# First output group moved onto the steady-state combine path: epilogue scaling, middle rows on GpSimd, and the setup token order

A Trainium2 kernel in Tile, reviewed for correctness before it was run.

## The reference

~~~python
import numpy as np
def setup_inputs():
    B, S, D, K = 8, 4096, 512, 8
    return {
        "x": np.random.randn(B, S, D).astype(np.float32),
        "kernel": np.random.randn(K, D, D).astype(np.float32),
    }
def reference(x, kernel):
    B, S, D = x.shape
    K = kernel.shape[0]
    out = np.zeros_like(x)
    for k in range(K):
        if k == 0:
            shifted = x
        else:
            shifted = np.concatenate([np.zeros((B, k, D), dtype=np.float32), x[:, :-k, :]], axis=1)
        out += np.matmul(shifted, kernel[k])
    return out.astype(np.float32)
import numpy as _np_drawn
_drawn = setup_inputs
def setup_inputs():
    _np_drawn.random.seed(254267279)
    return _drawn()
~~~

## The kernel before

This version passed the check below.

~~~python
from contextlib import ExitStack
import concourse.bass as bass
import concourse.tile as tile
from concourse import bass_utils, mybir
from concourse._compat import with_exitstack
from concourse.masks import make_identity
LO, HI, MID = 0, 1, 2
H1, H0, MI, PL = 0, 1, 2, 3
LEAF, EARLY = (3, 4), 6
@with_exitstack
def kernel_body(
    ctx: ExitStack,
    tc: tile.TileContext,
    x: bass.AP,
    kernel: bass.AP,
    out: bass.AP,
):
    nc = tc.nc
    B, S, D = x.shape
    K = kernel.shape[0]
    P = 128
    DC = D // P
    RUN = B * S // P
    G = S // RUN
    HEAD, STEP, R = K // 2, 12, 20
    NB = (RUN - HEAD) // STEP
    assert K == 8 and D == 512 and S % RUN == 0 and RUN == HEAD + NB * STEP
    bf = mybir.dt.bfloat16
    f32 = mybir.dt.float32
    ADD = mybir.AluOpType.add
    SUB = mybir.AluOpType.subtract
    MUL = mybir.AluOpType.mult
    PSUM = bass.MemoryType.PSUM
    xr = x.rearrange("b (g t) d -> (b g) t d", t=RUN)
    orr = out.rearrange("b (g t) d -> (b g) t d", t=RUN)
    kr = kernel.rearrange("k (c p) d -> p c k d", p=P)
    wpool = ctx.enter_context(tc.tile_pool(name="w", bufs=1))
    spool = ctx.enter_context(tc.tile_pool(name="s", bufs=1))
    ypool = ctx.enter_context(tc.tile_pool(name="y", bufs=5))
    dpool = ctx.enter_context(tc.tile_pool(name="xd", bufs=RUN // 4 - 3, space=bass.MemoryType.DRAM))
    ppool = ctx.enter_context(tc.tile_pool(name="p", bufs=1, space=PSUM))
    ctx.enter_context(tc.manual_schedule())
    W = {}
    for a in (H1, H0, MI):
        for b_ in (LO, HI, MID):
            for c_ in (LO, HI, MID):
                if a != H0 or b_ == MID or c_ != MID:
                    W[a, b_, c_] = wpool.tile([P, DC, D], bf, name=f"w{a}{b_}{c_}")
    WP = wpool.tile([P, 9 * DC, D], bf, name="w3")
    for i, bc in enumerate(((MID, HI), (MID, LO), (MID, MID), (LO, MID), (HI, MID),
                            (LO, HI), (HI, HI), (LO, LO), (HI, LO))):
        W[(PL, *bc)] = WP[:, DC * i:DC * i + DC]
    WX = wpool.tile([P, 9, D], bf, name="w4")
    W[H0, LO, MID], W[H0, HI, MID] = WX[:, 0:DC], WX[:, DC:2 * DC]
    XR = spool.tile([P, R, D], bf, name="XR")
    Z = spool.tile([P, 11, D], bf, name="Z")
    S = spool.tile([P, 5, D], bf, name="S")
    F = spool.tile([P, 4, D], bf, name="F")
    DT = spool.tile([P, D], f32, name="DT")
    ident = spool.tile([P, P], bf, name="ident")
    def wide(z):
        return z.bitcast(f32).rearrange("p (t b) d -> p t (b d)", b=2)
    H, zero = WP[:, 0:8], DT.bitcast(bf)[:, 0:D]
    xin = {0: W[MI, MID, MID], 4: W[MI, MID, HI], 8: W[MI, MID, LO]}
    last = {}
    def tt(o, a, b, op):
        last["dve"] = nc.vector.tensor_tensor(out=o, in0=a, in1=b, op=op)
    def stt(o, a, by, b, op):
        last["dve"] = nc.vector.scalar_tensor_tensor(out=o, in0=a, scalar=by, in1=b, op0=MUL, op1=op)
    def pair(k):
        return ppool.tile([P, 2, D], f32, name=f"pp{k}")
    def load(o, src):
        return nc.gpsimd.dma_start(out=o, in_=src)
    def rows(o, t, n):
        return load(o, xr[:, t:t + n, :])
    def transpose(t, src):
        o = place(t)
        nc.sync.dma_start_transpose(
            out=XR[:, o:o + 4, :].rearrange("p j (c m) -> p (j c) m", m=P),
            in_=src.rearrange("p j d -> p (j d)"))
    xd = {}
    def load_x(t):
        if t < RUN:
            xd[t] = dpool.tile([P, 4, D], bf, name="xd")
            return rows(xd[t], t, 4)
    def behind(i, k=0):
        if k > len(nodes) - 5:
            return
        tc.add_manual_dep(i.ins, last["dve"].ins.name,
                          mybir.DependencyInfo(mybir.DependencyClass.Sync, mybir.DependencyReason.DATA),
                          reason="behind")
    def transpose_x(t):
        if t < RUN:
            transpose(t, xd[t])
    def place(t):
        return (t + 4) % R
    def product(bank, comp, w, start):
        for c in range(DC):
            nc.tensor.matmul(bank, lhsT=comp[:, c * P:(c + 1) * P], rhs=w[:, c, :],
                             start=start and c == 0, stop=c == DC - 1,
                             skip_group_check=True)
    class Node:
        def __init__(self, k, t, a):
            self.k, self.t, self.a = k, t, a
            self.z, self.o = Z, 4 if a in (MI, H0) else 0
            self.leaf = k in LEAF
            self.shares = a == H0 and not self.leaf
            self.s = WX[:, 0:5] if k <= EARLY and k % 2 else S
            if k <= EARLY:
                self.A = WX[:, 5 + 2 * (k % 2):7 + 2 * (k % 2)]
            elif self.o:
                self.A = Z[:, 0:2]
            else:
                self.A = Z[:, 9:11]
            self.p = {}
    def zsum(o, t0, t1, n, op):
        done = 0
        while done < n:
            p0, p1 = place(t0 + done), place(t1 + done)
            m = min(n - done, R - p0, R - p1)
            tt(Z[:, o + done:o + done + m], XR[:, p0:p0 + m], XR[:, p1:p1 + m], op)
            done += m
    def node_z(n):
        t = n.t
        if n.a == PL:
            zsum(0, t - 3, t + 1, 7, ADD)
        elif n.a == MI:
            zsum(4, t + 1, t - 3, 7, SUB)
        elif n.a == H1:
            zsum(0, t - 7, t + 1, 7, SUB)
        else:
            zsum(7, t, t + 8, 4, SUB)
    def node_A(n):
        tt(n.A, n.z[:, n.o + 2:n.o + 4], n.z[:, n.o + 3:n.o + 5], ADD)
    def node_s(n):
        if n.shares:
            tt(n.s[:, 0:4], n.z[:, n.o + 1:n.o + 5], n.z[:, n.o + 3:n.o + 7], ADD)
        else:
            tt(n.s, n.z[:, n.o:n.o + 5], n.z[:, n.o + 2:n.o + 7], ADD)
    def node_F(n, b_):
        if n.leaf:
            return
        s, f = n.s, F[:, 2 * b_:2 * b_ + 2]
        if not n.shares:
            tt(f, s[:, 2 * b_:2 * b_ + 2], s[:, 2 * b_ + 1:2 * b_ + 3], ADD)
        elif b_ == LO:
            tt(f, s[:, 0:1].to_broadcast([P, 2, D]), s[:, 1:5:3], ADD)
        else:
            tt(f, s[:, 1:3], s[:, 2:4], ADD)
    def comps(n):
        s, a = n.s, n.A
        si, fi = ((4, 0, 1, 2, 3), (1, 0, 2, 3)) if n.shares else (range(5), range(4))
        return (n.z[:, n.o + 3], [a[:, 0], a[:, 1]], [s[:, j] for j in si], [F[:, j] for j in fi])
    def node_a1(n):
        n.q = pair(3)
        u, a, _, _ = comps(n)
        if n.leaf:
            product(n.q[:, 1], u, W[n.a, MID, MID], True)
            nc.scalar.mul(out=n.q[:, 0], in_=n.q[:, 1], mul=-1.0)
        else:
            product(n.q[:, 1], a[1], W[n.a, MID, HI], True)
            nc.scalar.copy(out=n.q[:, 0], in_=n.q[:, 1])
    def node_a0(n):
        product(n.q[:, 0], comps(n)[1][0], W[n.a, MID, LO], False)
    def node_u(n):
        u, a, _, _ = comps(n)
        if n.leaf:
            product(n.q[:, 1], a[1], W[n.a, MID, HI], False)
        else:
            product(n.q[:, 1], u, W[n.a, MID, MID], False)
    def node_seed(n, b_):
        n.p[b_] = pair((2 * n.k + b_) % 3)
        o, q = (n.p[b_], n.q) if n.leaf else (n.p[b_][:, 1], n.q[:, 1])
        if b_ == LO:
            nc.scalar.copy(out=o, in_=q)
        else:
            nc.scalar.mul(out=o, in_=q, mul=-1.0)
    def node_dts(n):
        if not n.leaf:
            nc.scalar.copy(out=DT, in_=n.q[:, 0])
    def node_v(n, b_):
        if not n.leaf:
            product(n.p[b_][:, 1], comps(n)[2][1 + 2 * b_], W[n.a, b_, MID], False)
    class Apart:
        def __init__(self, lo, hi):
            self.banks = lo, hi
        def __getitem__(self, i):
            return self.banks[i[1]][:, i[1]]
    def node_d(n, b_):
        if n.leaf:
            return
        if n.k == len(nodes) - 1 and b_ == HI:
            n.p[b_] = Apart(pair(3), n.p[b_])
        p = n.p[b_]
        if b_ == LO:
            tt(p[:, 0], DT, p[:, 1], SUB)
        else:
            stt(p[:, 0], p[:, 1], -1.0, DT, SUB)
    def node_l(n, b_, j):
        o = n.p[b_][:, j]
        if n.leaf:
            for c_ in (LO, HI):
                product(o, comps(n)[2][2 * b_ + j + c_], W[n.a, b_, c_], False)
        else:
            product(o, comps(n)[3][2 * b_ + j], W[n.a, b_, j], False)
    def store(t, y):
        nc.sync.dma_start(out=orr[:, t:t + 2, :], in_=y)
    cc, dd, yy = {}, {}, {}
    def y_tile():
        return ypool.tile([P, 2, D], f32, name="y")
    def node_e(n, b_):
        p, t = n.p[b_], n.t + 2 * b_
        first = n.k <= 4
        if n.a == PL:
            cc[b_] = y_tile()
            if first:
                nc.scalar.mul(out=cc[b_], in_=p, mul=0.5)
            else:
                nc.scalar.copy(out=cc[b_], in_=p)
                dd[b_] = y_tile()
                nc.scalar.mul(out=dd[b_], in_=cc[b_], mul=-0.5)
        elif n.a == MI:
            if first:
                dd[b_] = y_tile()
                stt(dd[b_], p, -0.5, cc[b_], ADD)
            else:
                stt(dd[b_], p, 0.5, dd[b_], ADD)
        elif n.a == H1:
            yy[b_] = yy.get(b_) or y_tile()
            if first or b_ == HI:
                tt(yy[b_], p, dd[b_], ADD if first else SUB)
                store(t, yy.pop(b_))
            else:
                tt(yy[b_][:, 0], p[:, 0], dd[b_][:, 0], SUB)
        elif n.k == len(nodes) - 1 and b_ == HI:
            for j, eng in ((HI, nc.scalar), (LO, nc.sync)):
                stt(dd[b_][:, j], dd[b_][:, j], -1.0, p[:, j], SUB)
                eng.dma_start(out=orr[:, t + 8 + j, :], in_=dd[b_][:, j])
        else:
            if first:
                tt(dd[b_], dd[b_], p, SUB)
            else:
                stt(dd[b_], dd[b_], -1.0, p, SUB)
            store(t + 8, dd[b_])
    def node_E(n):
        if n.a == H1 and n.k > 4:
            yy[LO] = yy.get(LO) or y_tile()
            nc.scalar.copy(out=yy[LO][:, 1], in_=n.p[LO][:, 1])
    def node_y(n):
        if n.a == H1 and n.k > 4:
            y = yy.pop(LO)
            behind(nc.gpsimd.tensor_tensor(out=y[:, 1], in0=y[:, 1], in1=dd[LO][:, 1], op=SUB))
            store(n.t, y)
    def middle(n, b_):
        stt(cc[b_], cc[b_], 2.0, dd[b_], SUB)
        store(n.t + 4 + 2 * b_, cc[b_])
    def middle_half(n, b_, j):
        behind(nc.gpsimd.tensor_tensor(out=cc[b_][:, j], in0=cc[b_][:, j], in1=dd[b_][:, j], op=ADD), b_ > j and n.k)
        halves[b_] = halves.get(b_, 0) + 1
        if b_ and n.k > len(nodes) - 5:
            nc.scalar.dma_start(out=orr[:, n.t + 6 + j, :], in_=cc[b_][:, j])
        elif halves[b_] % 2 == 0:
            store(n.t + 4 + 2 * b_, cc[b_])
    halves = {}
    def load_w(tap):
        n = K - 1 - tap
        load(W[n >> 2, n >> 1 & 1, n & 1], kr[:, :, tap, :])
    def terms(a, b_, c_):
        if a == MI and b_ != MID and c_ != MID:
            return W[H0, b_, c_], W[H1, b_, c_]
        if b_ == c_ == MID:
            return W[a, MID, LO], W[a, MID, HI]
        if b_ == MID:
            return W[a, HI, c_], W[a, LO, c_]
        return W[a, b_, LO], W[a, b_, HI]
    def wsum(a, b_, c_):
        p, m = terms(a, b_, c_)
        tt(W[a, b_, c_], p, m, SUB)
    def wminus(a, b_, c_):
        nc.scalar.mul(out=W[a, b_, c_], in_=terms(a, b_, c_)[1], mul=-1.0)
    def wplus(a, b_, c_):
        nc.gpsimd.dma_start(out=W[a, b_, c_], in_=terms(a, b_, c_)[0], accum_op=ADD)
    def plus(*which):
        for b_, c_ in which:
            tt(W[PL, b_, c_], W[H0, b_, c_], W[H1, b_, c_], ADD)
    bank = {}
    def fill(pw):
        for h in range(2):
            nc.tensor.matmul(pw[:, h], lhsT=zero[:, 0:P], rhs=zero, start=True, stop=True)
    def transpose_pe(name, k, src, t0, t1):
        o = pair(k).bitcast(bf).rearrange("p a (b d) -> p (a b) d", b=2)
        for t in range(t0, t1):
            for c in range(DC):
                nc.tensor.transpose(o[:, t - t0, c * P:(c + 1) * P], src[:, t, c * P:(c + 1) * P],
                                    ident)
        bank[name] = o[:, 0:t1 - t0]
    def to(z):
        return z.rearrange("p t (c m) -> p t c m", m=P)[:, :, :, 1:P]
    def prev(z):
        return z.rearrange("p t (c m) -> p t c m", m=P)[:, :, :, 0:P - 1]
    def history(eng, t, name):
        z = XR[:, place(t):place(t) + bank[name].shape[1]]
        eng(out=to(z), in_=prev(bank[name]))
        nc.vector.memset(z[:, :, 0:D:G], 0.0)
    def here(eng, t, name, a, b):
        eng(out=XR[:, place(t) + a:place(t) + b], in_=bank[name][:, a:b])
    def load_xin(t, a=0, b=4):
        rows(xin[t][:, a:b], t + a, b - a)
    XF = wide(WP[:, 8:16])
    def cast(eng, a, b):
        eng(out=xin[0][:, a:b], in_=XF[:, a:b])
    def direct(tap, t):
        n = K - 1 - tap
        product(pd[t // 2][:, t % 2], XR[:, place(t - tap)], W[n >> 2, n >> 1 & 1, n & 1], tap == 0)
    def direct_out(b_):
        y = y_tile()
        nc.scalar.copy(out=y, in_=pd[b_])
        store(2 * b_, y)
    def z_rows(n, a, b):
        zsum(a, n.t - 3 + a, n.t + 1 + a, b - a, ADD)
    def s_rows(n, a, b):
        tt(n.s[:, a:b], Z[:, a:b], Z[:, a + 2:b + 2], ADD)
    nodes = [None] + [Node(1 + 4 * k + i, HEAD + STEP * k, a) for k in range(NB)
                      for i, a in enumerate((PL, MI, H1, H0))]
    ORDER = """
        d1.1 l01.1 l00.1 s.2 a0.2 x12.0 u.2 l10.1 e1.0 s0.2 e0.1 s1.2 l11.1 v0.2 z.3 F0.2 A.3 F1.2 ga0.2
        v1.2 x20.1 dt.2 a1.3 d0.2 r0.2 l01.2 e1.1 l00.2 s.3 a0.3 u.3 gb0.2 d1.2 e0.2 l10.2 E0.2 z.4 F0.3
        r1.2 A.4 l11.2 s1.3 F1.3 s0.3 v0.3 v1.3 ya0.2 r2.2 dt.3 d0.3 a1.4 l01.3 e1.2 l00.3 s.4 gb1.2 a0.4
        d1.3 e0.3 u.4 l11.3 z.5 s0.4 F0.4 A.5 s1.4 dt.4 ga1.2 v0.4 v1.4 l10.3 d0.4 a1.5 d1.4 l00.4 l01.4
        a0.5 u.5 e0.4 F1.4 e1.3 s.5 s0.5 l10.4 dt.5 s1.5 z.6 A.6 x16.4 l11.4 F0.5 v0.5 v1.5 a1.6 d0.5 F1.5
    """.split()
    def rows_ahead(n, i):
        d = load_x(n.t + 3 * STEP + 4 * i)
        if d:
            behind(d)
    ACTS = {
        "z": node_z, "s": node_s, "A": node_A, "a1": node_a1, "a0": node_a0, "u": node_u,
        "F0": lambda n: node_F(n, 0), "F1": lambda n: node_F(n, 1),
        "s0": lambda n: node_seed(n, 0), "s1": lambda n: node_seed(n, 1), "dt": node_dts,
        "v0": lambda n: node_v(n, 0), "v1": lambda n: node_v(n, 1),
        "d0": lambda n: node_d(n, 0), "d1": lambda n: node_d(n, 1),
        "l00": lambda n: node_l(n, 0, LO), "l01": lambda n: node_l(n, 0, HI),
        "l10": lambda n: node_l(n, 1, LO), "l11": lambda n: node_l(n, 1, HI),
        "e0": lambda n: node_e(n, 0), "e1": lambda n: node_e(n, 1),
        "g0": lambda n: middle(n, 0), "g1": lambda n: middle(n, 1),
        "ga0": lambda n: middle_half(n, 0, 0), "gb0": lambda n: middle_half(n, 0, 1),
        "ga1": lambda n: middle_half(n, 1, 0), "gb1": lambda n: middle_half(n, 1, 1),
        "x12": lambda n: transpose_x(n.t + 12), "x16": lambda n: transpose_x(n.t + 16),
        "x20": lambda n: transpose_x(n.t + 20),
        "r0": lambda n: rows_ahead(n, 0), "r1": lambda n: rows_ahead(n, 1), "r2": lambda n: rows_ahead(n, 2),
        "E0": node_E, "ya0": node_y,
        "wl": lambda n: wsum(H0, LO, MID), "wh": lambda n: wsum(H0, HI, MID),
    }
    done = set()
    def do(name, k):
        if k < len(nodes) and (name, k) not in done:
            done.add((name, k))
            ACTS[name](nodes[k])
    PE_T = {"x0": (2, xin[0], 0, 4), "h4": (3, H, 4, 8), "h3": (2, H, 1, 4), "x4": (3, xin[4], 0, 4),
            "x8": (2, xin[8], 0, 2), "x9": (2, xin[8], 2, 4)}
    BITS = (LO, HI, MID)
    FIRST = {
        "zero": lambda: nc.vector.memset(zero, 0.0),
        "X0": lambda: nc.sync.dma_start(out=XF, in_=xr[:, 0:4, :]),
        "k2": lambda: cast(nc.vector.tensor_copy, 2, 4), "k0": lambda: cast(nc.scalar.copy, 0, 2),
        "id": lambda: make_identity(nc, ident),
        "H4": lambda: rows(H[:, 4:8], RUN - 4, 4), "H3": lambda: rows(H[:, 1:4], RUN - 7, 3),
        "X4": lambda: load_xin(4), "X8": lambda: load_xin(8, 0, 2), "X9": lambda: load_xin(8, 2, 4),
        "ch4": lambda: history(nc.scalar.copy, -4, "h4"), "ch3": lambda: history(nc.scalar.copy, -7, "h3"),
    }
    PARTS = {
        "za": lambda n: z_rows(n, 0, 5), "zb": lambda n: z_rows(n, 5, 7),
        "sa": lambda n: s_rows(n, 0, 3), "sb": lambda n: s_rows(n, 3, 5),
    }
    SETUP = """
        zero X0 k2 id f2 f3 f2 f3 f2 f3 f2 H4 k0 tx0 w0 w4 f3 f3 cx0a th4 cx0b f2 ch4 D01 D00 D02 D03 D42 f2
        w1 D40 D11 D13 s211 w5 w3 s210 D10 w7 D53 p310 s212 p311 p300 s312 H3 w6 D12 D41 s020 D30 D43 D33 w2
        X4 D51 D31 s120 s320 th3 X8 D73 s200 ch3 D63 s121 p301 D32 D62 D52 D50 D21 s201 tx4 s321 tx8 D70
        cx4a s202 s302 s221 X9 D20 cx8a s322 D71 cx4b f3 za.1 A.1 L12 tx9 D23 cx9a sa.1 D60 zb.1 a1.1 L16
        s021 sb.1 D61 f2 u.1 z.2 a0.1 F1.1 A.2 out0 dt.1 D72 s0.1 s1.1 s220 F0.1 L20 L24 L28 L32 L36 D22
        v0.1 d0.1 s222 a1.2 s.2 v1.1 out1 l01.1 l00.1 d1.1 e0.1 u.2 a0.2 T12 l10.1 z.3 T20 l11.1 s1.2 s022
        s0.2 v0.2 dt.2 F0.2 A.3 d0.2 a1.3 F1.2 v1.2 l01.2 l00.2 a0.3 u.3 e1.1 d1.2 s0.3 s122 s.3 e0.2 l11.2
        z.4 T16 l10.2 l00.3 s1.3 a1.4 A.4 l01.3 u.4 e1.2 B48 s.4 z.5 l11.3 g0.3 g1.4 s002 a0.4 s012 T24 e0.3
        s0.4 A.5 l10.3 e1.3 l01.4 s1.4 l00.4 B40 a1.5 l10.4 B44 s.5 u.5 e0.4 s1.5 s0.5 l11.4 z.6 F0.5 A.6
        a0.5 dt.5 e1.4 v0.5 v1.5 a1.6 d0.5 d1.5
    """.split()
    def act(token):
        name, _, k = token.partition(".")
        if token in FIRST:
            FIRST[token]()
        elif k:
            if name in PARTS:
                done.add((name[0], int(k)))
                PARTS[name](nodes[int(k)])
            else:
                do(name, int(k))
        elif name.startswith("out"):
            direct_out(int(name[3:]))
        elif name[0] == "f":
            fill(pair(int(name[1:])))
        elif name[0] == "w":
            load_w(int(name[1:]))
        elif name[0] == "T":
            transpose_x(int(name[1:]))
        elif name[0] == "L":
            load_x(int(name[1:]))
        elif name[0] == "B":
            behind(load_x(int(name[1:])))
        elif name[0] == "t":
            p = PE_T[name[1:]]
            transpose_pe(name[1:], *p)
        elif name[0] == "c":
            t, h = int(name[2:3]), name[3:]
            lo = 0 if h == "a" else 2
            src = "x" + str(t)
            here(nc.scalar.copy, {0: 0, 4: 4, 8: 8, 9: 10}[t], src, lo, lo + 2)
        elif name[0] == "D":
            direct(int(name[1]), int(name[2]))
        elif name[0] in "sp":
            a, b_, c_ = (int(i) for i in name[1:])
            if name[0] == "p":
                plus((b_, c_))
            else:
                wsum(a, b_, c_)
    pd = {0: pair(0), 1: pair(1)}
    done |= {(name, k) for name in ("F0", "F1", "dt", "v0", "v1", "d0", "d1") for k in LEAF}
    for token in SETUP:
        act(token)
    done |= {(name, k) for name in ("ga0", "gb0", "ga1", "gb1", "x12", "x16", "x20")
             for k in (1, 2, 3, 4)}
    LATE = {(0, "F1.4"): [("wl", 8)], (1, "s.2"): [("wh", 8)]}
    for m in range(NB):
        for token in ORDER:
            name, i = token.split(".")
            if m or name[0] != "r":
                do(name, 4 * m + int(i) + 1)
            for late in LATE.pop((m, token), ()):
                do(*late)
    assert not LATE
_INS = ['x', 'kernel']
_OUTS = [((8, 4096, 512), 'float32')]
def kernel(**inputs):
    import numpy as _np
    import concourse.bacc as _bacc
    import concourse.tile as _tile
    from concourse import mybir as _mybir
    from concourse.bass_utils import run_bass_kernel_spmd as _run
    nc = _bacc.Bacc("TRN2", target_bir_lowering=False, num_devices=1)
    arrays, args = {}, []
    for name in _INS:
        a = _np.ascontiguousarray(inputs[name])
        if a.dtype.kind in "iu":
            a = a.astype(_np.int64)
        arrays[f"in_{name}_dram"] = a
        args.append(nc.dram_tensor(f"in_{name}_dram", a.shape, _mybir.dt.from_np(a.dtype), kind="ExternalInput").ap())
    for i, (shape, dtype) in enumerate(_OUTS):
        dt = _mybir.dt.from_np(_np.dtype(dtype))
        args.append(nc.dram_tensor(f"out_{i}_dram", shape, dt, kind="ExternalOutput").ap())
    with _tile.TileContext(nc) as tc:
        kernel_body(tc, *args)
    r = _run(nc, [arrays], core_ids=[0])
    got = tuple(r.results[0][f"out_{i}_dram"] for i in range(len(_OUTS)))
    return got[0]
~~~

## The change

The prologue used its own arithmetic for the first twelve-row group: a halved `cc`, a positive `dd`, and a fused `middle` on VectorE. The change removes that special case. Every group now copies the PL product to `cc`, keeps `dd` as half of MI minus PL, and forms the middle rows on GpSimd with `middle_half`. The setup schedule takes `ga`/`gb` tokens in place of `g0.3 g1.4`, and the `first` branches and `middle` disappear.

~~~diff
--- before.py
+++ after.py
@@ -209,52 +209,38 @@
     def y_tile():
         return ypool.tile([P, 2, D], f32, name="y")
     def node_e(n, b_):
         p, t = n.p[b_], n.t + 2 * b_
-        first = n.k <= 4
         if n.a == PL:
             cc[b_] = y_tile()
-            if first:
-                nc.scalar.mul(out=cc[b_], in_=p, mul=0.5)
-            else:
-                nc.scalar.copy(out=cc[b_], in_=p)
-                dd[b_] = y_tile()
-                nc.scalar.mul(out=dd[b_], in_=cc[b_], mul=-0.5)
+            nc.scalar.copy(out=cc[b_], in_=p)
+            dd[b_] = y_tile()
+            nc.scalar.mul(out=dd[b_], in_=cc[b_], mul=-0.5)
         elif n.a == MI:
-            if first:
-                dd[b_] = y_tile()
-                stt(dd[b_], p, -0.5, cc[b_], ADD)
-            else:
-                stt(dd[b_], p, 0.5, dd[b_], ADD)
+            stt(dd[b_], p, 0.5, dd[b_], ADD)
         elif n.a == H1:
             yy[b_] = yy.get(b_) or y_tile()
-            if first or b_ == HI:
-                tt(yy[b_], p, dd[b_], ADD if first else SUB)
+            if b_ == HI:
+                tt(yy[b_], p, dd[b_], SUB)
                 store(t, yy.pop(b_))
             else:
                 tt(yy[b_][:, 0], p[:, 0], dd[b_][:, 0], SUB)
         elif n.k == len(nodes) - 1 and b_ == HI:
             for j, eng in ((HI, nc.scalar), (LO, nc.sync)):
                 stt(dd[b_][:, j], dd[b_][:, j], -1.0, p[:, j], SUB)
                 eng.dma_start(out=orr[:, t + 8 + j, :], in_=dd[b_][:, j])
         else:
-            if first:
-                tt(dd[b_], dd[b_], p, SUB)
-            else:
-                stt(dd[b_], dd[b_], -1.0, p, SUB)
+            stt(dd[b_], dd[b_], -1.0, p, SUB)
             store(t + 8, dd[b_])
     def node_E(n):
-        if n.a == H1 and n.k > 4:
+        if n.a == H1:
             yy[LO] = yy.get(LO) or y_tile()
             nc.scalar.copy(out=yy[LO][:, 1], in_=n.p[LO][:, 1])
     def node_y(n):
-        if n.a == H1 and n.k > 4:
+        if n.a == H1:
             y = yy.pop(LO)
             behind(nc.gpsimd.tensor_tensor(out=y[:, 1], in0=y[:, 1], in1=dd[LO][:, 1], op=SUB))
             store(n.t, y)
-    def middle(n, b_):
-        stt(cc[b_], cc[b_], 2.0, dd[b_], SUB)
-        store(n.t + 4 + 2 * b_, cc[b_])
     def middle_half(n, b_, j):
         behind(nc.gpsimd.tensor_tensor(out=cc[b_][:, j], in0=cc[b_][:, j], in1=dd[b_][:, j], op=ADD), b_ > j and n.k)
         halves[b_] = halves.get(b_, 0) + 1
         if b_ and n.k > len(nodes) - 5:
@@ -341,9 +327,8 @@
         "d0": lambda n: node_d(n, 0), "d1": lambda n: node_d(n, 1),
         "l00": lambda n: node_l(n, 0, LO), "l01": lambda n: node_l(n, 0, HI),
         "l10": lambda n: node_l(n, 1, LO), "l11": lambda n: node_l(n, 1, HI),
         "e0": lambda n: node_e(n, 0), "e1": lambda n: node_e(n, 1),
-        "g0": lambda n: middle(n, 0), "g1": lambda n: middle(n, 1),
         "ga0": lambda n: middle_half(n, 0, 0), "gb0": lambda n: middle_half(n, 0, 1),
         "ga1": lambda n: middle_half(n, 1, 0), "gb1": lambda n: middle_half(n, 1, 1),
         "x12": lambda n: transpose_x(n.t + 12), "x16": lambda n: transpose_x(n.t + 16),
         "x20": lambda n: transpose_x(n.t + 20),
@@ -379,10 +364,10 @@
         cx4a s202 s302 s221 X9 D20 cx8a s322 D71 cx4b f3 za.1 A.1 L12 tx9 D23 cx9a sa.1 D60 zb.1 a1.1 L16
         s021 sb.1 D61 f2 u.1 z.2 a0.1 F1.1 A.2 out0 dt.1 D72 s0.1 s1.1 s220 F0.1 L20 L24 L28 L32 L36 D22
         v0.1 d0.1 s222 a1.2 s.2 v1.1 out1 l01.1 l00.1 d1.1 e0.1 u.2 a0.2 T12 l10.1 z.3 T20 l11.1 s1.2 s022
         s0.2 v0.2 dt.2 F0.2 A.3 d0.2 a1.3 F1.2 v1.2 l01.2 l00.2 a0.3 u.3 e1.1 d1.2 s0.3 s122 s.3 e0.2 l11.2
-        z.4 T16 l10.2 l00.3 s1.3 a1.4 A.4 l01.3 u.4 e1.2 B48 s.4 z.5 l11.3 g0.3 g1.4 s002 a0.4 s012 T24 e0.3
-        s0.4 A.5 l10.3 e1.3 l01.4 s1.4 l00.4 B40 a1.5 l10.4 B44 s.5 u.5 e0.4 s1.5 s0.5 l11.4 z.6 F0.5 A.6
+        z.4 T16 l10.2 l00.3 s1.3 a1.4 A.4 l01.3 u.4 e1.2 B48 s.4 z.5 l11.3 s002 a0.4 s012 T24 e0.3
+        s0.4 A.5 l10.3 e1.3 ga0.3 gb0.3 l01.4 s1.4 l00.4 B40 a1.5 l10.4 B44 s.5 u.5 ga1.3 gb1.3 e0.4 s1.5 s0.5 l11.4 z.6 F0.5 A.6
         a0.5 dt.5 e1.4 v0.5 v1.5 a1.6 d0.5 d1.5
     """.split()
     def act(token):
         name, _, k = token.partition(".")
@@ -425,9 +410,9 @@
     pd = {0: pair(0), 1: pair(1)}
     done |= {(name, k) for name in ("F0", "F1", "dt", "v0", "v1", "d0", "d1") for k in LEAF}
     for token in SETUP:
         act(token)
-    done |= {(name, k) for name in ("ga0", "gb0", "ga1", "gb1", "x12", "x16", "x20")
+    done |= {(name, k) for name in ("x12", "x16", "x20")
              for k in (1, 2, 3, 4)}
     LATE = {(0, "F1.4"): [("wl", 8)], (1, "s.2"): [("wh", 8)]}
     for m in range(NB):
         for token in ORDER:
~~~

## The check

The check is the build for the chip, then a run in the instruction-level simulator with its race detector on. The run must end, and the outputs must be finite and agree with the reference within bounds. The ways it can end:

A. it passes
B. a data race: two accesses to the same memory (SBUF, PSUM or DRAM) that nothing orders, a PSUM bank conflict among them
C. a semaphore race: a wait that different increments can meet, or an increment or clear that is not ordered with a wait and can change what the wait sees
D. deadlock or hang: instructions wait on each other for ever, whether the build finds the cycle, the simulator stops, or the run times out
E. NaN or inf turns up in an output or on the way
F. wrong values: finite, but they differ from the reference by more than the check allows
G. a read of memory that was never written or still holds another tile's data, or an access out of bounds
H. the build refuses the kernel: no space, an operand or instruction that the hardware rules do not allow, or a check of the builder such as low-precision accumulation
I. the chip stops the program with an error

## The review, before the run

**Algebra.** The old path had `cc = PL/2`, `dd = PL/2 - MI/2`, and middle `2*cc - dd = (PL+MI)/2`. The new one has `cc = PL`, `dd = (MI-PL)/2`, and middle `cc + dd = (PL+MI)/2`. H1 becomes `p - dd` and H0 becomes `-dd - p`. Both match the old results, so signs and scales are safe.

**Middle rows against the overwrite of `dd`.** `ga0.3 gb0.3` and `ga1.3 gb1.3` follow `e1.2` and precede `e0.4`/`e1.4`. Once they are in `done`, ORDER skips them. Safe in data order.

**The `y` slots.** `ypool` has `bufs=5`, and every `y_tile()` shares the tag `y`.
- `out0` and `out1` are stored and released early.
- `e0.1` now takes two slots (`cc[0]`, `dd[0]`), and `e1.1` takes two more (`cc[1]`, `dd[1]`).
- `e0.3` takes the fifth for `yy[0]`. It no longer stores that tile, because the LO branch writes only `yy[b_][:, 0]`.
- `e1.3` needs a sixth slot for `yy[1]`.

At `e1.3` none of the five can be released:
- `cc[0]` is stored after `gb0.3`.
- `cc[1]` is stored after `gb1.3`.
- `dd[0]` and `dd[1]` are stored by `e0.4` and `e1.4`, which come later on VectorE.
- `yy[0]` is stored by `ya0.3`, later still.

Letting GpSimd run ahead does not help. `middle_half` wraps its instruction in `behind(...)`, which makes it wait for `last["dve"]`. At `ga0.3` that is `e1.3`'s own `tt(yy[b_], p, dd[b_], SUB)`. So `e1.3` waits for the slot of `cc[0]`, that slot waits for the store after `gb0.3`, and `gb0.3` waits for `e1.3`. This is a closed cycle.

The old setup avoided it. `g0.3 g1.4` stored both `cc` tiles before `e0.3`, and `e0.3` stored `yy[0]` at once. Steady-state ORDER also avoids it: `gb0.2` precedes `e0.2`, and `ya0.2` precedes `e1.2`.

**`E0.3` and `ya0.3`.** The guards `n.k > 4` are gone, but SETUP contains neither token and `done` does not list them. They therefore run from ORDER at m=0, where `E0.2` and `ya0.2` map to node 3.
- `node_E` then reads `n.p[LO]`, which is `pair(6 % 3)`, tag `pp0` with one buffer. In SETUP, `s1.4` has already seeded a new `pair(8+1)`, also `pp0`.
- The old tile's release waits for `E0.3`. `E0.3` is on ScalarE behind `s1.4`, and `s1.4` waits for that release. This is a second cycle.
- Even with spare slots, `ya0.3` would subtract `dd[LO][:, 1]` after `e0.4` had replaced it with the H0 result. Output row `t+1` of the first group would be wrong.

**Other checks.**
- `dd` exists before MI uses it, since PL creates it.
- `yy[HI]` is popped at `e1.3`.
- The `halves` counts stay even: each `b_` gains two per group, so stores still fire on the second half.
- The last-group paths are unchanged, and `len(nodes) - 5 = 80` does not affect node 3.
- GpSimd touches only SBUF in `middle_half` and `node_y`; the PSUM read is the ScalarE copy in `node_E`. This respects the rule in the Trainium skill's "PSUM — Partial Sum Buffer" page that GpSimd cannot access PSUM.
- Shapes and dtypes match the steady-state groups that already passed.
- The transposes, `xd` loads and weight sums are untouched.

**Least trusted place.** The setup fragment `e0.3 s0.4 A.5 l10.3 e1.3 ga0.3 gb0.3`, together with the missing `E0.3`/`ya0.3`. The slot cycle should be found at build, before any value is computed.

Chances: A 3%, B 1%, C 1%, D 85%, E 0.5%, F 3%, G 4%, H 2%, I 0.5%.

Forecast: D

## The result

The version deadlocked.

~~~text
DeadlockException: Deadlock detected!
Tile pp0_641 (needed by I-642, InstActivation from kernel.py::177) is waiting for a slot of tag 'pp0' (without tag= or offset=, a tile's tag is its name) of pool 'p' (bufs=1); all of that tag's slots are held by pp0_549.
Tile y_627 (needed by I-628, InstTensorTensor from kernel.py::67) is waiting for a slot of tag 'y' (without tag= or offset=, a tile's tag is its name) of pool 'y' (bufs=5); all of that tag's slots are held by y_481, y_483, y_544, y_546, y_614.
Tile pp3_653 (needed by I-654, InstMatmult from kernel.py::99) is waiting for a slot of tag 'pp3' (without tag= or offset=, a tile's tag is its name) of pool 'p' (bufs=1); all of that tag's slots are held by pp3_574.
If the tiles on a line above must be live at the same time, raise bufs= for their tag or give some of them another tag.
  line 444, in kernel: with _tile.TileContext(nc) as tc:
~~~

## The repair

A later version passed the same check. Against the failing version:

~~~diff
--- before.py
+++ after.py
@@ -210,17 +210,25 @@
         return ypool.tile([P, 2, D], f32, name="y")
     def node_e(n, b_):
         p, t = n.p[b_], n.t + 2 * b_
+        first = n.k <= 4
         if n.a == PL:
             cc[b_] = y_tile()
-            nc.scalar.copy(out=cc[b_], in_=p)
-            dd[b_] = y_tile()
-            nc.scalar.mul(out=dd[b_], in_=cc[b_], mul=-0.5)
+            if first:
+                nc.scalar.mul(out=cc[b_], in_=p, mul=0.5)
+            else:
+                nc.scalar.copy(out=cc[b_], in_=p)
+                dd[b_] = y_tile()
+                nc.scalar.mul(out=dd[b_], in_=cc[b_], mul=-0.5)
         elif n.a == MI:
-            stt(dd[b_], p, 0.5, dd[b_], ADD)
+            if first:
+                dd[b_] = y_tile()
+                stt(dd[b_], p, -0.5, cc[b_], ADD)
+            else:
+                stt(dd[b_], p, 0.5, dd[b_], ADD)
         elif n.a == H1:
             yy[b_] = yy.get(b_) or y_tile()
-            if b_ == HI:
-                tt(yy[b_], p, dd[b_], SUB)
+            if first or b_ == HI:
+                tt(yy[b_], p, dd[b_], ADD if first else SUB)
                 store(t, yy.pop(b_))
             else:
                 tt(yy[b_][:, 0], p[:, 0], dd[b_][:, 0], SUB)
@@ -229,17 +237,23 @@
                 stt(dd[b_][:, j], dd[b_][:, j], -1.0, p[:, j], SUB)
                 eng.dma_start(out=orr[:, t + 8 + j, :], in_=dd[b_][:, j])
         else:
-            stt(dd[b_], dd[b_], -1.0, p, SUB)
+            if first:
+                tt(dd[b_], dd[b_], p, SUB)
+            else:
+                stt(dd[b_], dd[b_], -1.0, p, SUB)
             store(t + 8, dd[b_])
     def node_E(n):
-        if n.a == H1:
+        if n.a == H1 and n.k > 4:
             yy[LO] = yy.get(LO) or y_tile()
             nc.scalar.copy(out=yy[LO][:, 1], in_=n.p[LO][:, 1])
     def node_y(n):
-        if n.a == H1:
+        if n.a == H1 and n.k > 4:
             y = yy.pop(LO)
             behind(nc.gpsimd.tensor_tensor(out=y[:, 1], in0=y[:, 1], in1=dd[LO][:, 1], op=SUB))
             store(n.t, y)
+    def middle(n, b_):
+        stt(cc[b_], cc[b_], 2.0, dd[b_], SUB)
+        store(n.t + 4 + 2 * b_, cc[b_])
     def middle_half(n, b_, j):
         behind(nc.gpsimd.tensor_tensor(out=cc[b_][:, j], in0=cc[b_][:, j], in1=dd[b_][:, j], op=ADD), b_ > j and n.k)
         halves[b_] = halves.get(b_, 0) + 1
@@ -311,7 +325,7 @@
     ORDER = """
         d1.1 l01.1 l00.1 s.2 a0.2 x12.0 u.2 l10.1 e1.0 s0.2 e0.1 s1.2 l11.1 v0.2 z.3 F0.2 A.3 F1.2 ga0.2
         v1.2 x20.1 dt.2 a1.3 d0.2 r0.2 l01.2 e1.1 l00.2 s.3 a0.3 u.3 gb0.2 d1.2 e0.2 l10.2 E0.2 z.4 F0.3
-        r1.2 A.4 l11.2 s1.3 F1.3 s0.3 v0.3 v1.3 ya0.2 r2.2 dt.3 d0.3 a1.4 l01.3 e1.2 l00.3 s.4 gb1.2 a0.4
+        r1.2 A.4 l11.2 s1.3 F1.3 s0.3 v0.3 v1.3 r2.2 dt.3 d0.3 a1.4 l01.3 l00.3 s.4 ya0.2 gb1.2 e1.2 a0.4
         d1.3 e0.3 u.4 l11.3 z.5 s0.4 F0.4 A.5 s1.4 dt.4 ga1.2 v0.4 v1.4 l10.3 d0.4 a1.5 d1.4 l00.4 l01.4
         a0.5 u.5 e0.4 F1.4 e1.3 s.5 s0.5 l10.4 dt.5 s1.5 z.6 A.6 x16.4 l11.4 F0.5 v0.5 v1.5 a1.6 d0.5 F1.5
     """.split()
@@ -328,6 +342,7 @@
         "l00": lambda n: node_l(n, 0, LO), "l01": lambda n: node_l(n, 0, HI),
         "l10": lambda n: node_l(n, 1, LO), "l11": lambda n: node_l(n, 1, HI),
         "e0": lambda n: node_e(n, 0), "e1": lambda n: node_e(n, 1),
+        "g0": lambda n: middle(n, 0), "g1": lambda n: middle(n, 1),
         "ga0": lambda n: middle_half(n, 0, 0), "gb0": lambda n: middle_half(n, 0, 1),
         "ga1": lambda n: middle_half(n, 1, 0), "gb1": lambda n: middle_half(n, 1, 1),
         "x12": lambda n: transpose_x(n.t + 12), "x16": lambda n: transpose_x(n.t + 16),
@@ -365,8 +380,8 @@
         s021 sb.1 D61 f2 u.1 z.2 a0.1 F1.1 A.2 out0 dt.1 D72 s0.1 s1.1 s220 F0.1 L20 L24 L28 L32 L36 D22
         v0.1 d0.1 s222 a1.2 s.2 v1.1 out1 l01.1 l00.1 d1.1 e0.1 u.2 a0.2 T12 l10.1 z.3 T20 l11.1 s1.2 s022
         s0.2 v0.2 dt.2 F0.2 A.3 d0.2 a1.3 F1.2 v1.2 l01.2 l00.2 a0.3 u.3 e1.1 d1.2 s0.3 s122 s.3 e0.2 l11.2
-        z.4 T16 l10.2 l00.3 s1.3 a1.4 A.4 l01.3 u.4 e1.2 B48 s.4 z.5 l11.3 s002 a0.4 s012 T24 e0.3
-        s0.4 A.5 l10.3 e1.3 ga0.3 gb0.3 l01.4 s1.4 l00.4 B40 a1.5 l10.4 B44 s.5 u.5 ga1.3 gb1.3 e0.4 s1.5 s0.5 l11.4 z.6 F0.5 A.6
+        z.4 T16 l10.2 l00.3 s1.3 a1.4 A.4 l01.3 u.4 e1.2 B48 s.4 z.5 l11.3 g0.3 g1.4 s002 a0.4 s012 T24 e0.3
+        s0.4 A.5 l10.3 e1.3 l01.4 s1.4 l00.4 B40 a1.5 l10.4 B44 s.5 u.5 e0.4 s1.5 s0.5 l11.4 z.6 F0.5 A.6
         a0.5 dt.5 e1.4 v0.5 v1.5 a1.6 d0.5 d1.5
     """.split()
     def act(token):
@@ -411,7 +426,7 @@
     done |= {(name, k) for name in ("F0", "F1", "dt", "v0", "v1", "d0", "d1") for k in LEAF}
     for token in SETUP:
         act(token)
-    done |= {(name, k) for name in ("x12", "x16", "x20")
+    done |= {(name, k) for name in ("ga0", "gb0", "ga1", "gb1", "x12", "x16", "x20")
              for k in (1, 2, 3, 4)}
     LATE = {(0, "F1.4"): [("wl", 8)], (1, "s.2"): [("wh", 8)]}
     for m in range(NB):
~~~

## Which parts matter

Each of these was run through the same check:

- only the part of the repair at lines 213 to 223 (from `if n.a == PL:`) of the failing version: deadlocked, as before
- only the part of the repair at lines 239 to 243 (from `if n.a == H1:`) of the failing version: deadlocked, as before
- only the part of the repair at lines 314 to 314 (from `r1.2 A.4 l11.2 s1.3 F1.3 s0.3 v0.3 v1.3 ya0.2 r2.2 dt.3 d0.3 a1.4 l01.`) of the failing version: deadlocked, as before
- the repair without its part at lines 232 to 235 (from `stt(dd[b_], dd[b_], -1.0, p, SUB)`) of the failing version: deadlocked, as before
- the repair without its part at lines 314 to 314 (from `r1.2 A.4 l11.2 s1.3 F1.3 s0.3 v0.3 v1.3 ya0.2 r2.2 dt.3 d0.3 a1.4 l01.`) of the failing version: passed the check
- the repair without its part at lines 368 to 414 (from `z.4 T16 l10.2 l00.3 s1.3 a1.4 A.4 l01.3 u.4 e1.2 B48 s.4 z.5 l11.3 s00`) of the failing version: gave wrong values ("output 0 (8, 4096, 512): relative error 1.981e-01 (under 2e-2 is asked for); farthest at (1, 3851, 48): 501.5638427734375 for 32.60005187988281")

## Why

**The `y` line.** SETUP runs these `y_tile()` calls in code order: `out0` and `out1`, then two in `e0.1` (`cc[0]`, `dd[0]`), two in `e1.1` (`cc[1]`, `dd[1]`), one in `e0.3` (`yy[0]`) and one in `e1.3` (`yy[1]`). The direct outputs are stored at once, so five tiles are still live when `e1.3` asks for a sixth from `bufs=5`. That matches the tool: holders `y_481, y_483, y_544, y_546, y_614`, waiter `y_627`, whose first writer is a tensor_tensor, as in `tt(yy[b_], p, dd[b_], SUB)`.

Everything that would free a holder stands after `e1.3` in code order:
- `cc[0]` and `cc[1]` need `ga0.3 gb0.3` and `ga1.3 gb1.3`. These pass through `behind`, so they wait for `last["dve"]`. At `ga0.3` that is the `tt` of `e1.3` itself.
- `dd[0]` and `dd[1]` need `e0.4` and `e1.4`, later on VectorE.
- `yy[0]` is stored only by `ya0.3`, which runs from ORDER.

So `e1.3` waits for a slot, and each slot waits for work behind `e1.3`.

**The `pp0` line.** Seeds use `pair((2 * n.k + b_) % 3)`. `s0.3` gives 6 % 3 = 0, `s1.3` gives 1, `s0.4` gives 2 and `s1.4` gives 9 % 3 = 0. The holder `pp0_549` is therefore node 3's LO tile, and `pp0_641` is the tile of `s1.4`. With the guard `n.k > 4` gone, the ORDER token `E0.2` at m=0 becomes `node_E` on node 3. It reads `n.p[LO][:, 1]` on ScalarE, after `s1.4` in code order. `s1.4` waits for that read, and the read stands behind `s1.4` on the same engine. This cycle does not need the first.

**The `pp3` line.** The next `pair(3)` after node 4's `q` is in `a1.5`. That `q` is read by `s1.4`, which is stuck, so this line is a consequence.

**What cures it.**
- The part at 213 to 223 restores `store(t, yy.pop(b_))` at `e0.3` and delays `dd` to `e0.2`/`e1.2`. At `e1.3` a slot then comes free. Alone it still deadlocked, because `node_E` keeps its late read.
- The part at 232 to 235 holds the `node_E` guard and the H0 sign. Without it the repair deadlocked. The sign takes no slot, so the guard decides.
- The part at 368 to 414 puts back `g0.3 g1.4`. Without it the run ended with wrong values, so it is not needed against the deadlock. `cc + dd` with the halved `cc` gives PL - MI/2 instead of (PL+MI)/2. The farthest error is at row 3851, and 3851 mod 256 = 11 = 4 + 4 + 2 + 1, a middle row of the first group.
- The part at 314 has nothing to do with it: the repair passes without it.
- The parts at 239 to 243 and at 314 each deadlocked when applied alone.

The repair cures the fault by taking the first group off the steady path again. It does not make the shared path fit.

**Not settled.** The partial runs print no tiles, so which cycle stopped each one is inferred. Placing `E0.3` and `ya0.3` in SETUP before the slots are needed, or raising `bufs`, was not run.

## On a chip

No program reaches the chip, because the cycle is found when the kernel is built. The waits are real and not a checker's rule: issued as they stand, VectorE and ScalarE would wait for ever. The Trainium skill's "Debugging Trainium Hangs" page lists an unsatisfiable set of dependencies among the causes of a hang.

## The review in hindsight

The forecast was right, and both cycles were found before the run. The deciding step was counting live `y` tiles at `e1.3`: "`e1.3` needs a sixth slot for `yy[1]`", followed by the check that none of the five could be released. It also closed the escape through GpSimd by reading what `last["dve"]` is at `ga0.3`.

The second find was "SETUP contains neither token and `done` does not list them", which places `E0.3` in ORDER, after `s1.4` has asked for `pp0` again. The run of the repair without its part at 232 to 235 agrees with this being a cycle of its own, though it prints no tiles.

The review did not foresee the `pp3` line, but that line only follows from the stuck `s1.4`. Its remark that `ya0.3` would subtract an overwritten `dd[LO][:, 1]` agrees with the code; no run shown reached that point (not run).

## What to carry to other kernels

When a special first trip is folded into a steady path, recount the live tiles of each tag along the prologue's own order, since the prologue may lack the steps that free slots in the loop. When a guard is removed, find every place that now calls the function and the position of that call in the engine's order: a late read keeps its tile's slot until then. A wait added for pacing, such as `behind`, counts as an edge of the cycle. After a slot fault is fixed, check the formulas too, because restoring one half of a paired change can end in wrong values.
